# Tail of the final norm: order of the row sums and row transposes, and the split of the scaled prompt rows into pieces for output

A Trainium2 kernel in raw Bass, reviewed for correctness before it was run.

## The reference

~~~python
import functools
import jax, jax.numpy as jnp
from jax import lax
import numpy as np
D_MODEL = 1024
BATCH = 1
SEQ = 256
DEPTH = 2
DEC_BATCH = 8
DEC_SEQ = 1
PAST_LEN = 1024
PAGE_SIZE = 128
N_A_LAYERS = DEPTH // 2
N_B_LAYERS = DEPTH - N_A_LAYERS
CHUNK = 128
D_SGU = 2 * D_MODEL
SGU_GROUPS = 8
SGU_GROUP_DIM = D_SGU // SGU_GROUPS
N_HEADS = 16
QK_NOPE_DIM = 128
QK_ROPE_DIM = 64
V_HEAD_DIM = 128
Q_LORA_RANK = 384
KV_LORA_RANK = 256
ROPE_THETA = 10000.0
D_FF = -(-8 * D_MODEL // (3 * 256)) * 256
ATTN_SCALE = (QK_NOPE_DIM + QK_ROPE_DIM) ** -0.5
EPS = 1e-6
Q_BLOCK = 128
kernel_name = "yoco_chunk_sgu_mla_decoder_step"
def rmsnorm(x, g):
    xf = x.astype(jnp.float32)
    y = xf * lax.rsqrt(jnp.mean(xf * xf, axis=-1, keepdims=True) + EPS)
    return (y * g.astype(jnp.float32)).astype(x.dtype)
def rope(x, pos):
    inv = ROPE_THETA ** (-jnp.arange(0, QK_ROPE_DIM, 2, dtype=jnp.float32) / QK_ROPE_DIM)
    ang = pos[:, None] * inv[None, :]
    ang = ang.reshape((ang.shape[0],) + (1,) * (x.ndim - 3) + (ang.shape[1],))
    cos, sin = jnp.cos(ang), jnp.sin(ang)
    x1, x2 = jnp.split(x.astype(jnp.float32), 2, axis=-1)
    return jnp.concatenate([x1 * cos - x2 * sin, x2 * cos + x1 * sin], axis=-1).astype(x.dtype)
def swiglu(h, w_in, w_out):
    g, u = jnp.split(h @ w_in, 2, axis=-1)
    return (jax.nn.silu(g) * u) @ w_out
def chunk_sgu(h, w_in, v_norm, w_s, b_s, w_out):
    z = jax.nn.gelu(h @ w_in)
    u, v = jnp.split(z, 2, axis=-1)
    v = rmsnorm(v, v_norm)
    B, L, _ = v.shape
    Lp = -(-L // CHUNK) * CHUNK
    vp = jnp.pad(v, ((0, 0), (0, Lp - L), (0, 0)))
    vc = vp.reshape(B, Lp // CHUNK, CHUNK, SGU_GROUPS, SGU_GROUP_DIM)
    ws = w_s * jnp.tril(jnp.ones((CHUNK, CHUNK), dtype=w_s.dtype))
    mixed = jnp.einsum('gts,bcsgd->bctgd', ws, vc) + jnp.transpose(b_s)[:, :, None]
    mixed = mixed.reshape(B, Lp, D_SGU)[:, :L]
    return (u * mixed) @ w_out, v
def shared_kv(h, norm_g, w_dkv, lat_norm, pos):
    ckr = rmsnorm(h, norm_g) @ w_dkv
    c = rmsnorm(ckr[..., :KV_LORA_RANK], lat_norm)
    kr = rope(ckr[..., KV_LORA_RANK:], pos)
    return c, kr
def mla_query(hn, w_dq, q_norm, w_uq, w_uk, pos):
    B, L, _ = hn.shape
    cq = rmsnorm(hn @ w_dq, q_norm)
    q = (cq @ w_uq).reshape(B, L, N_HEADS, QK_NOPE_DIM + QK_ROPE_DIM)
    q_nope, q_rope = q[..., :QK_NOPE_DIM], q[..., QK_NOPE_DIM:]
    q_rope = rope(q_rope, pos)
    q_lat = jnp.einsum('blhd,chd->blhc', q_nope, w_uk)
    return q_lat, q_rope
def attend_prompt(q_lat, q_rope, c, kr):
    B, L = q_lat.shape[:2]
    qb = min(Q_BLOCK, L)
    nb = L // qb
    ql = q_lat.reshape(B, nb, qb, N_HEADS, KV_LORA_RANK).transpose(1, 0, 2, 3, 4)
    qr = q_rope.reshape(B, nb, qb, N_HEADS, QK_ROPE_DIM).transpose(1, 0, 2, 3, 4)
    kpos = jnp.arange(L)
    def block(args):
        i, qlb, qrb = args
        s = (jnp.einsum('bqhc,bkc->bhqk', qlb, c, preferred_element_type=jnp.float32)
             + jnp.einsum('bqhr,bkr->bhqk', qrb, kr, preferred_element_type=jnp.float32)) * ATTN_SCALE
        qpos = i * qb + jnp.arange(qb)
        s = jnp.where(kpos[None, :] <= qpos[:, None], s, -jnp.inf)
        p = jax.nn.softmax(s, axis=-1).astype(c.dtype)
        return jnp.einsum('bhqk,bkc->bqhc', p, c)
    o = lax.map(block, (jnp.arange(nb), ql, qr))
    return o.transpose(1, 0, 2, 3, 4).reshape(B, L, N_HEADS, KV_LORA_RANK)
def attend_sample(q_lat, q_rope, c_new, kr_new, c_past, kr_past):
    s_past = (jnp.einsum('bqhc,bkc->bhqk', q_lat, c_past, preferred_element_type=jnp.float32)
              + jnp.einsum('bqhr,bkr->bhqk', q_rope, kr_past, preferred_element_type=jnp.float32))
    s_new = (jnp.einsum('bqhc,bkc->bhqk', q_lat, c_new, preferred_element_type=jnp.float32)
             + jnp.einsum('bqhr,bkr->bhqk', q_rope, kr_new, preferred_element_type=jnp.float32))
    n = c_new.shape[1]
    s_new = jnp.where(jnp.tril(jnp.ones((n, n), dtype=bool)), s_new, -jnp.inf)
    s = jnp.concatenate([s_past, s_new], axis=-1) * ATTN_SCALE
    p = jax.nn.softmax(s, axis=-1).astype(c_new.dtype)
    P = c_past.shape[1]
    return (jnp.einsum('bhqk,bkc->bqhc', p[..., :P], c_past)
            + jnp.einsum('bhqk,bkc->bqhc', p[..., P:], c_new))
def trunk(x, pos, attend, norm_mix, sgu_w_in, sgu_v_norm, sgu_w_s, sgu_b_s, sgu_w_out,
          norm_ffn, ffn_w_in, ffn_w_out, kv_norm, w_dkv, kv_latent_norm, w_uk, w_uv,
          w_dq, q_norm, w_uq, w_o, final_norm):
    h = x
    v_rows = []
    c = kr = None
    for l in range(DEPTH):
        hn = rmsnorm(h, norm_mix[l])
        if l < N_A_LAYERS:
            a_out, v = chunk_sgu(hn, sgu_w_in[l], sgu_v_norm[l], sgu_w_s[l], sgu_b_s[l], sgu_w_out[l])
            h = h + a_out
            v_rows.append(v)
        else:
            j = l - N_A_LAYERS
            q_lat, q_rope = mla_query(hn, w_dq[j], q_norm[j], w_uq[j], w_uk, pos)
            o_lat = attend(q_lat, q_rope, c, kr)
            o = jnp.einsum('blhc,chv->blhv', o_lat, w_uv)
            h = h + o.reshape(o.shape[0], o.shape[1], N_HEADS * V_HEAD_DIM) @ w_o[j]
        h = h + swiglu(rmsnorm(h, norm_ffn[l]), ffn_w_in[l], ffn_w_out[l])
        if l == N_A_LAYERS - 1:
            c, kr = shared_kv(h, kv_norm, w_dkv, kv_latent_norm, pos)
    return rmsnorm(h, final_norm), c, kr, jnp.stack(v_rows)
def setup_inputs(seed: int = 0) -> dict:
    key = jax.random.key(seed)
    ks = jax.random.split(key, 26)
    f32 = jnp.float32
    def w(k, shape, fan_in):
        return jax.random.normal(k, shape, f32) * fan_in ** -0.5
    def gain(k, shape):
        return 1.0 + 0.05 * jax.random.normal(k, shape, f32)
    n_pages = PAST_LEN // PAGE_SIZE
    n_used = DEC_BATCH * n_pages
    n_phys = n_used + max(1, n_used // 4)
    perm = jax.random.permutation(ks[3], n_phys)[:n_used]
    page_table = perm.reshape(DEC_BATCH, n_pages).astype(jnp.int32)
    return {
        "x_prompt": jax.random.normal(ks[0], (BATCH, SEQ, D_MODEL), f32),
        "x_sample": jax.random.normal(ks[1], (DEC_BATCH, DEC_SEQ, D_MODEL), f32),
        "cache_kv_latent": jax.random.normal(ks[2], (n_phys, PAGE_SIZE, KV_LORA_RANK), f32),
        "cache_k_rope": jax.random.normal(ks[4], (n_phys, PAGE_SIZE, QK_ROPE_DIM), f32),
        "page_table": page_table,
        "norm_mix": gain(ks[5], (DEPTH, D_MODEL)),
        "sgu_w_in": w(ks[6], (N_A_LAYERS, D_MODEL, 2 * D_SGU), D_MODEL),
        "sgu_v_norm": gain(ks[7], (N_A_LAYERS, D_SGU)),
        "sgu_w_s": 0.5 * w(ks[8], (N_A_LAYERS, SGU_GROUPS, CHUNK, CHUNK), CHUNK),
        "sgu_b_s": 1.0 + 0.1 * jax.random.normal(ks[9], (N_A_LAYERS, SGU_GROUPS, CHUNK), f32),
        "sgu_w_out": w(ks[10], (N_A_LAYERS, D_SGU, D_MODEL), D_SGU),
        "norm_ffn": gain(ks[11], (DEPTH, D_MODEL)),
        "ffn_w_in": w(ks[12], (DEPTH, D_MODEL, 2 * D_FF), D_MODEL),
        "ffn_w_out": w(ks[13], (DEPTH, D_FF, D_MODEL), D_FF),
        "kv_norm": gain(ks[14], (D_MODEL,)),
        "w_dkv": w(ks[15], (D_MODEL, KV_LORA_RANK + QK_ROPE_DIM), D_MODEL),
        "kv_latent_norm": gain(ks[16], (KV_LORA_RANK,)),
        "w_uk": w(ks[17], (KV_LORA_RANK, N_HEADS, QK_NOPE_DIM), KV_LORA_RANK),
        "w_uv": w(ks[18], (KV_LORA_RANK, N_HEADS, V_HEAD_DIM), KV_LORA_RANK),
        "w_dq": w(ks[19], (N_B_LAYERS, D_MODEL, Q_LORA_RANK), D_MODEL),
        "q_norm": gain(ks[20], (N_B_LAYERS, Q_LORA_RANK)),
        "w_uq": w(ks[21], (N_B_LAYERS, Q_LORA_RANK, N_HEADS * (QK_NOPE_DIM + QK_ROPE_DIM)), Q_LORA_RANK),
        "w_o": w(ks[22], (N_B_LAYERS, N_HEADS * V_HEAD_DIM, D_MODEL), N_HEADS * V_HEAD_DIM),
        "final_norm": gain(ks[23], (D_MODEL,)),
    }
def reference(x_prompt, x_sample, cache_kv_latent, cache_k_rope, page_table,
              norm_mix, sgu_w_in, sgu_v_norm, sgu_w_s, sgu_b_s, sgu_w_out,
              norm_ffn, ffn_w_in, ffn_w_out, kv_norm, w_dkv, kv_latent_norm, w_uk, w_uv,
              w_dq, q_norm, w_uq, w_o, final_norm):
    params = (norm_mix, sgu_w_in, sgu_v_norm, sgu_w_s, sgu_b_s, sgu_w_out,
              norm_ffn, ffn_w_in, ffn_w_out, kv_norm, w_dkv, kv_latent_norm, w_uk, w_uv,
              w_dq, q_norm, w_uq, w_o, final_norm)
    pos_p = jnp.arange(x_prompt.shape[1], dtype=jnp.float32)
    y_prompt, kv_latent_prompt, k_rope_prompt, _ = trunk(x_prompt, pos_p, attend_prompt, *params)
    n_seq, n_pages = page_table.shape
    c_past = cache_kv_latent[page_table].reshape(n_seq, n_pages * PAGE_SIZE, KV_LORA_RANK)
    kr_past = cache_k_rope[page_table].reshape(n_seq, n_pages * PAGE_SIZE, QK_ROPE_DIM)
    pos_s = jnp.arange(x_sample.shape[1], dtype=jnp.float32) + PAST_LEN
    attend_s = functools.partial(attend_sample, c_past=c_past, kr_past=kr_past)
    y_sample, kv_latent_sample, k_rope_sample, sgu_v_sample = trunk(x_sample, pos_s, attend_s, *params)
    return (y_prompt, y_sample, kv_latent_prompt, k_rope_prompt, kv_latent_sample, k_rope_sample, sgu_v_sample)
_drawn_inputs = setup_inputs
def setup_inputs(seed=0):
    import zlib
    import numpy as np
    out = dict(_drawn_inputs(seed))
    spreads = {}
    factors = {'q_norm': 8.0}
    for name, (base, spread) in spreads.items():
        noise = np.random.default_rng([zlib.crc32(name.encode()), seed]).standard_normal(out[name].shape)
        drawn = base * np.exp(spread * noise) if base else spread * noise
        out[name] = __import__('jax').numpy.asarray(drawn.astype(out[name].dtype))
    for name, factor in factors.items():
        out[name] = (out[name] * factor).astype(out[name].dtype)
    return out
~~~

## The kernel before

This version passed the check below.

Parts that the change does not touch are left out, as marked.

~~~python
from contextlib import ExitStack
import numpy as np
import concourse.bass as bass
from concourse import mybir
F32 = mybir.dt.float32
F32R = mybir.dt.float32r
I32 = mybir.dt.int32
ACT = mybir.ActivationFunctionType
ALU = mybir.AluOpType
AX = mybir.AxisListType.X
P = 128
D = 1024
NP_, NS = 256, 8
T = NP_ + NS
KD = D // P
DS = 2048
KS = DS // P
GROUPS = 8
FF = 2816
KF = FF // P
H = 16
PAIRS = H // 2
LAT, ROPE, NOPE = 256, 64, 128
KL = LAT // P
QR = 384
KQ = QR // P
PAGES, PHYS = 8, 80
KEYT = LAT + ROPE
PAGE = KEYT + LAT
BUFS = 3
SCALE = float((NOPE + ROPE) ** -0.5)
EPS = 1e-6
NEG = -3.0e38
PAST = 1024
THETA = 10000.0
BLK = 8
SLAB = BLK * P
RING = 4
AHEAD = 3
BANKS = 4
FO = 3
X2_AT = 24736
STAGES = {}
# ... lines 44 to 50 left out
SLABS = _s
NORMS = [("mix0", D, KD), ("v", DS, KS), ("ffn0", D, KD), ("mix1", D, KD), ("q", QR, KQ), ("lat", LAT, KL),
         ("ffn1", D, KD), ("final", D, KD)]
NQ = {name: q for q, (name, _, _) in enumerate(NORMS)}
ACC0 = [sum(n for _, _, n in NORMS[:q]) for q in range(len(NORMS))]
SQ0 = [sum(n for _, _, n in NORMS[:q]) for q in range(len(NORMS))]
STEPS = 2
WARM = 9
# ... lines 59 to 64 left out
def build(nc, xT, w_stream, w_uv, gains, v_gain, lat_gain, q_gain, wsT, ws00_in, bs, cosT, sinT, w_ukT, pages, table,
          y_out, ys_out, c_out, kr_out, v_out):
    with ExitStack() as ctx:
        def sb(name, shape, dt=F32, c=ctx):
            return c.enter_context(nc.sbuf_tensor(name, shape, dt))
        def sem(name):
            return ctx.enter_context(nc.semaphore(name))
        ps = ctx.enter_context(nc.psum_tensor("ps", [P, 8, 512], F32))
# ... lines 73 to 93 left out
        G = {"mix0": 0, "mix1": 1, "ffn0": 2, "ffn1": 3, "kv": 4, "final": 5}
# ... lines 95 to 132 left out
        kr = sb("kr", [P, T])
        cThi = sb("cThi", [P, KL, NP_], F32R)
        cTlo = sb("cTlo", [P, KL, NP_], F32R)
        krboth = sb("krboth", [P, 2, NP_], F32R)
        pg = sb("pg", [P, BUFS, PAGES, PAGE])
        qsl = sb("qsl", [P, KL, NS, H])
        qsr = sb("qsr", [P, 2, NS, H])
        qns = sb("qns", [P, H, NS])
        krhi, krlo = krboth[:, 0], krboth[:, 1]
        swap = work[:, 6, 0:P]
        total_hi = sb("total_hi", [P, T], F32R)
        total_lo = sb("total_lo", [P, T], F32R)
        SPLIT_SUMS = ("ffn0", "mix1", "q", "ffn1")
        halves = lambda x: x.rearrange("p (a k) -> p a k", a=2)
        flat_hi, flat_lo = (x[:].rearrange("p a b -> p (a b)") for x in (xhi, xlo))
        cqhi, cqlo = (x[:, 0:3 * T].rearrange("p (a b) -> p a b", a=3) for x in (flat_hi, flat_lo))
        kboth = flat_hi[:, 0:4 * NP_].rearrange("p (l a k) -> p l a k", l=2, a=2)
        khi, klo = kboth[:, 0], kboth[:, 1]
        vhi, vlo = (halves(flat_lo[:, x * 2 * NP_:(x + 1) * 2 * NP_]) for x in range(2))
        pthi, ptlo = (halves(x[:, 4 * NP_:4 * NP_ + 6 * P]) for x in (flat_hi, flat_lo))
        half = [slice(0, P), slice(P, T)]
        flat_raw = raw[:].rearrange("p r k -> p (r k)")
        rows_out = flat_raw[:, 0:2 * D].rearrange("p (c k) -> p c k", c=2)
        result_s = flat_raw[:, 2 * D:2 * D + KD * NS].rearrange("p (k s) -> p k s", k=KD)
        fo1_n = STAGES["fo1"][1]
        ROWS = [(6, 7), ((fo1_n + 4) % BANKS, (fo1_n + 5) % BANKS)]
        row_sums = ps[:, 4, 0:NS + 2]
        yl = sb("yl", [P, NS + 2])
        Rl = sb("Rl", [P, NS + 2])
        acc = ps[:, 5, 0:T]
        Rq = tt[:, 2, :]
        pr = tt[:].rearrange("p a t -> p (a t)")[:, 0:6 * P].rearrange("p (e k) -> p e k", e=2)
        ps_ = sq[:].rearrange("p a t -> p (a t)")[:, 0:2 * P]
        pT = sq[:].rearrange("p a t -> p (a t)")[:, 2 * P:4 * P].rearrange("p (b k) -> p b k", b=2)
        flat = work[:].rearrange("p a t -> p (a t)")
        os_ = flat[:, 0:NS * LAT].rearrange("p (s c) -> p s c", s=NS)
        qlt = flat[:, 0:4 * LAT].rearrange("p (a c) -> p a c", a=4)
        qrs = flat[:, 7 * T:7 * T + PAIRS * NS].rearrange("p (a s) -> p a s", a=PAIRS)
        last_pages = pg[:, BUFS - 1].rearrange("p g k -> p (g k)")
        ukT = last_pages[:, 0:H * LAT].rearrange("p (h c) -> p h c", h=H)
        uvraw = last_pages[:, 0:H * LAT].rearrange("p (h v) -> p h v", v=P)
        scratch = pg[:, 0].rearrange("p g k -> p (g k)")
        taken = [0]
        def room(p, n):
            taken[0] += n
            return scratch[0:p, taken[0] - n:taken[0]]
        by_strip = lambda x: x.rearrange("p (j h) -> p j h", j=5)
        dd, ww = by_strip(room(NS, 5 * H)), by_strip(room(NS, 5 * H))
        lw = room(NS, 4 * H).rearrange("p (j h) -> p j h", j=4)
        ll, mn, wn = (room(NS, H) for _ in range(3))
        l4, rr, nsn = (ps[0:NS, 5, 3 * P + 64 + x * H:3 * P + 64 + (x + 1) * H] for x in range(3))
        wt = room(NS, P).rearrange("p (j h) -> p j h", j=4)
        wnd = room(NS, NS * H).rearrange("p (s h) -> p s h", s=NS)
        nst = room(NS, NS * H).rearrange("p (s h) -> p s h", s=NS)
        cNs = room(NS, LAT)
# ... lines 188 to 196 left out
        pages_ready = [sem(f"pages_ready{r}") for r in range(BUFS)]
        v_saved, ckr_saved, y_saved, ys_saved = map(sem, ("v_saved", "ckr_saved", "y_saved", "ys_saved"))
        const_done, wsm_done = map(sem, ("const_done", "wsm_done"))
        hi_ready, lo_ready, slab_used = map(sem, ("hi_ready", "lo_ready", "slab_used"))
# ... lines 201 to 231 left out
        wnd_done, wtt_done, selw_done, ol_done, olc_done, olt_done, ols_done, uvs_done, ov_done, ovt_done, ohis_done, olos_done = map(
            sem, ("wnd_done", "wtt_done", "selw_done", "ol_done", "olc_done", "olt_done", "ols_done", "uvs_done", "ov_done", "ovt_done",
                  "ohis_done", "olos_done"))
        y_done, hg_done = map(sem, ("y_done", "hg_done"))
        hl_done, sql_done, yt_done, ys_done, ya_done = map(sem, ("hl_done", "sql_done", "yt_done", "ys_done", "ya_done"))
        EARLY, EARLY_BANK, TWICE = 4, 7, 10
        LATER = 11
        X0 = {"mix0": 0, "ffn0": KD, "mix1": 2 * KD, "ffn1": 4 * KD}
        QA_S, QA_N = STAGES["qa"]
        PR_S = STAGES["pr"][0]
        WO_S = STAGES["wo"][0]
        MID = (0, 2, 3, 4, 6, 7, None, None)
        END = (1, None, None, 5, None, None, None, None)
        JOIN = 5
        CATCH = (6, 10)
        ahead_of = lambda u_: None if u_ - 1 in CATCH else 3 - sum(u_ > c for c in CATCH)
        FIRST_WO, WO_BANK = 8, 7
        def wait_query(e, x):
# ... lines 250 to 261 left out
        def _(sp):
            def load(c, i=0, k=0):
                wait(sp, lo_ready, c - RING + 1, i, k)
                sp.dma_start(raw[:, c % RING, :], w_stream[i * k + c if k else c]).then_inc(raw_ready[c % RING], 16)
            sp.dma_start(raw[:, 0, 0:SLAB // 2], w_stream[0][:, 0:SLAB // 2]).then_inc(raw_first, 16)
            def load_rows(q):
                sp.dma_start(h[:, 2 * q:2 * q + 2, :], xT[:, 2 * q:2 * q + 2, :]).then_inc(h_in[q], 16)
            load_rows(0)
            load_rows(1)
            sp.dma_start(raw[:, 1, 0:SLAB // 2], w_stream[1][:, 0:SLAB // 2]).then_inc(raw_second, 16)
            sp.dma_start(raw[:, 0, SLAB // 2:SLAB], w_stream[0][:, SLAB // 2:SLAB]).then_inc(raw_ready[0], 16)
            load_rows(2)
            load_rows(3)
            sp.dma_start(raw[:, 1, SLAB // 2:SLAB], w_stream[1][:, SLAB // 2:SLAB]).then_inc(raw_ready[1], 16)
            for c in range(2, 2 * RING):
                load(c)
            sp.dma_start(gv[:].rearrange("p k o -> p (k o)"), v_gain).then_inc(sgu_in, 16)
            sp.dma_start(wsraw[:], wsT).then_inc(sgu_in, 16)
            sp.dma_start(bsb[:].rearrange("p g t -> p (g t)"), bs).then_inc(sgu_in, 16)
            sp.dma_start(ws00[:].rearrange("p g o -> p (g o)"), ws00_in).then_inc(sgu_in, 16)
            sp.dma_start(cosb[:], cosT).then_inc(rope_in, 16)
            sp.dma_start(sinb[:], sinT).then_inc(rope_in, 16)
            sp.dma_start(gl[:].rearrange("p k o -> p (k o)"), lat_gain).then_inc(rope_in, 16)
            sp.dma_start(gq[:].rearrange("p k o -> p (k o)"), q_gain).then_inc(rope_in, 16)
            sp.dma_start(tab[:], table).then_inc(tab_in, 16)
            def page_number(s, g):
                return sp.value_load(tab[0:1, s * PAGES + g:s * PAGES + g + 1], min_val=0, max_val=PHYS - 1)
            def load_page(s, g, at):
                sp.dma_start(pg[:, s % BUFS, g, :], pages[at]).then_inc(pages_ready[s % BUFS], 16)
            def load_pages(s):
                for g in range(PAGES):
                    load_page(s, g, numbers[(s - 2) * PAGES + g])
            f0 = STAGES["fi0"][0]
            for c in range(2 * RING, f0 + 2 * RING):
                load(c)
            sp.wait_ge(tab_in, 16)
            sp.wait_ge(slab_used, f0)
            for x in range(2 * PAGES):
                load_page(x // PAGES, x % PAGES, page_number(x // PAGES, x % PAGES))
                load(f0 + 2 * RING + 2 * x)
                load(f0 + 2 * RING + 2 * x + 1)
            numbers = []
            for c in range(f0 + 2 * RING + 4 * PAGES, QA_S + 2 * RING):
                load(c)
                for x in range(len(numbers), min(len(numbers) + 2, (NS - 2) * PAGES)):
                    numbers.append(page_number(2 + x // PAGES, x % PAGES))
            sp.wait_ge(slab_used, QA_S)
            sp.dma_start(ukT, w_ukT).then_inc(uk_in, 16)
            for c in range(QA_S + 2 * RING, PR_S + 6):
                load(c)
            sp.wait_ge(ql_done, 2)
            load_pages(2)
            load(PR_S + 6)
            for s in range(3, NS):
                sp.wait_ge(spv_done, s - 2)
                load_pages(s)
                if s in (4, 5):
                    load(PR_S + 3 + s)
            sp.wait_ge(spv_done, NS - 2)
            sp.dma_start(uvraw, w_uv).then_inc(uv_in, 16)
            for c in range(PR_S + 9, SLABS):
                load(c)
            for x in range(2):
                part = slice(x * 4 * P, (x + 1) * 4 * P)
                for c, done in enumerate((ya_done, y_done)):
                    sp.wait_ge(done, x + 1)
                    sp.dma_start(y_out[:, c, part], rows_out[:, c, part]).then_inc(y_saved, 16)
            sp.wait_ge(y_saved, 16 * 4)
        @block.gpsimd
        def _(pool):
            def splits(first, last):
                def one(c, i=0, k=0):
                    wait(pool, hi_ready, c + 1, i, k)
                    pool.tensor_tensor(wlo[:, c % RING, :], raw[:, c % RING, :], whi[:, c % RING, :].bitcast(F32),
                                       ALU.subtract).then_inc(lo_ready, 1)
                n = (last - first) // RING
                if n > 1:
                    with pool.Fori(0, n) as i:
                        for c in range(RING):
                            one(first + c, i, RING)
                    first += n * RING
                for c in range(first, last):
                    one(c)
            pool.memset(ones, 1.0).then_inc(const_done, 1)
            pool.memset(eps[:], EPS).then_inc(const_done, 1)
            pool.memset(one[:], 1.0).then_inc(const_done, 1)
            pool.memset(ident[:], 0.0).then_inc(const_done, 1)
            pool.memset(mask[:], 0.0).then_inc(const_done, 1)
            pool.memset(off_diag[:], 0.0).then_inc(const_done, 1)
            pool.memset(on_diag[:], 1.0).then_inc(const_done, 1)
            pool.memset(strips[:], 0.0).then_inc(const_done, 1)
            pool.wait_ge(const_done, 8)
            pool.affine_select(out=ident[:], in_=ident[:], compare_op=ALU.not_equal, fill=1.0, base=0,
                               pattern=[[-1, P]], channel_multiplier=1).then_inc(const_done, 1)
# ... lines 356 to 388 left out
            pool.wait_ge(rms_ready, NQ["final"] + 1)
            pool.tensor_tensor(result_s, h[:, :, NP_:T], Rl[:, 0:NS].unsqueeze(1).broadcast_to([P, KD, NS]),
                               ALU.mult).then_inc(ys_done, 1)
            pool.wait_ge(ys_done, 1)
# ... lines 393 to 395 left out
        def _(act):
# ... lines 397 to 442 left out
            def first_high(m):
                act.wait_ge(h_in[m // 2], 16)
                gained("mix0", m)
            def first_split(c, half, ready, done):
                act.wait_ge(ready, 16)
                w = slice(half * SLAB // 2, (half + 1) * SLAB // 2)
                act.activation(whi[:, c, w], raw[:, c, w], ACT.Copy).then_inc(done, 1)
            first_split(0, 0, raw_first, hi_first)
            for m in range(KD // 2):
# ... lines 452 to 519 left out
            def residual(stage, name, per):
                s0, n0 = STAGES[stage]
                def chunk(m, i, k):
                    for z in range(per):
                        split(s0 + per * m + AHEAD + z, i, per * k)
                    if m == KD - 1:
                        table(ACT.Abs_reciprocal_sqrt)
                    if name == "final" and m == KD - 1:
                        last_tile(m)
                        return
                    wait(act, psum_read, n0 + m + 1, i, k)
                    prepare(name, m, i, k)
                for m in range(KD):
                    chunk(m, 0, 0)
            def last_tile(m):
                q = NQ["final"]
                act.wait_ge(acc_done, ACC0[q] + m - 1)
                for z in range(2):
                    act.wait_ge(hl_done, z + 1)
                    act.activation(sq[:, m % 2, half[z]], h[:, m, half[z]], ACT.Square).then_inc(sql_done, 1)
                act.wait_ge(sum_done, q + 1)
                act.activation(yl[:], row_sums, ACT.Abs_reciprocal_sqrt, bias=eps[:, 0:1],
                               scale=1.0 / NORMS[q][1]).then_inc(root_done, 1)
                act.wait_ge(sql_done, 2)
                act.activation(h[:, m, :], h[:, m, :], ACT.Copy, scale=gn[:, G["final"], m, :]).then_inc(hg_done, 1)
                act.wait_ge(lo_ready, SLABS)
                act.wait_ge(rms_ready, q + 1)
                for x in range(2):
                    act.wait_ge(yt_done, 4 * x + 4)
                    act.activation(rows_out[:, 0, x * 4 * P:(x + 1) * 4 * P], ps[:, ROWS[x][0], :], ACT.Copy,
                                   scale=Rl[:, NS:NS + 1]).then_inc(ya_done, 1)
            def ffn_in(layer):
                s0, n0 = STAGES[f"fi{layer}"]
                A0 = KF * layer
                def pair(w, i):
                    split(s0 + 2 * w + AHEAD, i, 4)
                    wait(act, gsc_done, A0 + w + 1, i, 2)
                    wait(act, act_done, A0 + w - 1, i, 2)
                    act.activation(sq[:, w % 2, :], ps[:, (n0 + 2 * w) % BANKS, 0:T], ACT.Silu).then_inc(silu_done, 1)
                    split(s0 + 2 * w + AHEAD + 1, i, 4)
                    wait(act, act_done, A0 + w + 1, i, 2)
                    act.activation(ahi[:, i * 2 + w, :], ps[:, (n0 + 2 * w + 1) % BANKS, 0:T],
                                   ACT.Copy).then_inc(ahi_done, 1)
                root(f"ffn{layer}", ACT.Silu)
                if layer == 0:
                    act.wait_ge(v_saved, 16)
                else:
                    act.wait_ge(ckr_saved, 32)
                for w in range(2):
                    pair(w, 0)
                with act.Fori(1, KF // 2) as i:
                    for w in range(2):
                        pair(w, i)
            residual("so", "ffn0", 2)
            ffn_in(0)
            residual("fo0", "mix1", FO)
            s0, n0 = STAGES["dq"]
# ... lines 577 to 594 left out
            split(s0 + 2 + AHEAD)
            def splits_up_to(c, done):
                for x in range(done, c):
                    split(x)
                return max(c, done)
            def turned_queries(p):
                act.wait_ge(qr_done, p + 1)
                act.activation(qrs[:, p, :], turned_bank(p)[:, NP_:T], ACT.Copy).then_inc(qrs_done, 1)
                for e in range(2):
                    r = slice(64 * e, 64 * e + 64)
                    act.activation(qrb[r, 2 * p + e, :], turned_bank(p)[r, 0:NP_], ACT.Copy).then_inc(qrhi_done, 1)
            def queries(p, done):
                for e in range(2):
                    x = 3 * p + 1 + e
                    wait_query(act, x)
                    act.activation(qns[:, 2 * p + e, :], ps[:, 1 + e, NP_:T], ACT.Copy).then_inc(qns_done, 1)
                    act.activation(ohi[:, 2 * p + e, :], ps[:, 1 + e, 0:T], ACT.Copy).then_inc(qnhi_done, 1)
                    done = splits_up_to(min(QA_S + KQ * x // BLK + AHEAD + 1, PR_S + AHEAD), done)
                return done
            done = queries(0, QA_S + AHEAD)
            root("lat")
            act.wait_ge(krsum_done, 1)
            act.activation(krhi, ps[:, 5, 0:NP_], ACT.Copy).then_inc(krhi_done, 1)
            act.activation(kr[:], ps[:, 5, 0:T], ACT.Copy).then_inc(kr_done, 1)
            done = queries(1, done)
            table(ACT.Exp)
            for g in range(1, PAIRS // 2):
                turned_queries(2 * g - 2)
                turned_queries(2 * g - 1)
                done = queries(2 * g, done)
                if g == 2:
                    act.wait_ge(c_done, KL)
                    act.activation(cThi[:], ps[:, 6:8, 0:NP_], ACT.Copy).then_inc(cthi_done, 1)
                done = queries(2 * g + 1, done)
                if g == 2:
                    act.activation(cT[:], ps[:, 6:8, 0:T], ACT.Copy).then_inc(ct_done, 1)
# ... lines 631 to 638 left out
            def exponentials(p, e):
                act.wait_ge(nm_done, 2 * p + e + 1)
                for part, (lo, hi_) in enumerate(((0, P), (P, 3 * P))):
                    act.activation(pr[:, e, lo:hi_], pr[:, e, lo:hi_], ACT.Exp, bias=nmh[:, e, part:part + 1],
                                   accum_out=rsh[:, e, part:part + 1]).then_inc(exp_done, 1)
            def turned_high(p, e):
                act.wait_ge(pt_done, 2 * p + e + 1)
# ... lines 646 to 709 left out
        def _(dve):
# ... lines 711 to 752 left out
            def gained(name, m, at, i=0, k=0):
                per = 2 if name == "mix1" else 1
                for z, (gain, hi, lo) in enumerate(((name, xhi, xlo), ("kv", x2hi, x2lo))[:per]):
                    wait(dve, xhi_done, X0[name] + per * m + z + 1, i, per * k)
                    dve.scalar_tensor_tensor(out=lo[:, at, :], in0=h[:, at, :], scalar=gn[:, G[gain], at, :],
# ... lines 758 to 762 left out
            dve.wait_ge(gains_in, 16)
            def first_slab_low(c, half, ready, done):
                dve.wait_ge(ready, c + 1)
                w = slice(half * SLAB // 2, (half + 1) * SLAB // 2)
                lo_of(wlo[:, c, w], raw[:, c, w], whi[:, c, w]).then_inc(done, 1)
            for m in range(KD // 2):
                gained("mix0", m, m)
# ... lines 770 to 989 left out
            def query_turned_low(p):
                for e in range(2):
                    dve.wait_ge(qrhi_done, 2 * p + e + 1)
                    r, other = slice(64 * e, 64 * e + 64), slice(64 - 64 * e, 128 - 64 * e)
                    lo_of(qrb[other, 2 * p + e, :], turned_bank(p)[r, 0:NP_], qrb[r, 2 * p + e, :]).then_inc(qrlo_done, 1)
            query_rope(0)
# ... lines 996 to 1056 left out
            def normal(p, e):
                dve.wait_ge(exp_done, 2 * (2 * p + e) + 2)
                dve.reciprocal(rih[:, e, :], rsh[:, e, :]).then_inc(ri_done, 1)
                dve.wait_ge(ri_done, 2 * p + e + 1)
                for part, (lo, hi_) in enumerate(((0, P), (P, 3 * P))):
                    dve.tensor_scalar(pr[:, e, lo:hi_], pr[:, e, lo:hi_], rih[:, e, part:part + 1], None,
                                      ALU.mult).then_inc(pn_done, 1)
            def turned_low(p, e):
# ... lines 1065 to 1123 left out
                normal(p, 0)
                normal(p, 1)
                if p == PAIRS - 1:
                    dve.wait_ge(ohis_done, 1)
                    lo_of(olo[:, :, NP_:T], ps[:, 4, :].rearrange("p (h s) -> p h s", h=H)[:, :, 0:NS],
                          ohi[:, :, NP_:T]).then_inc(olos_done, 1)
                values_low(p)
                if MID[p] is not None:
                    sample_maximum(MID[p])
                turned_low(p, 0)
                turned_low(p, 1)
                if p < PAIRS - 1:
                    keys_low(p + 1)
                if p == JOIN:
                    differences()
                if p == JOIN + 1:
                    dve.wait_ge(olt_done, 1)
                    dve.tensor_copy(ols, ps[:, 5, :].rearrange("p (c s k) -> p c k s", c=KL, s=NS)[:, :, 0:H]).then_inc(
                        ols_done, 1)
                heads_low(p)
                if END[p] is not None:
                    sample_maximum(END[p])
            residual("wo", "ffn1", 2)
            ffn_in(1)
            residual("fo1", "final", FO)
            refined(NQ["final"], row_sums, yl[:], Rl[:])
            dve.wait_ge(lo_ready, SLABS)
            for x in range(2):
                dve.wait_ge(yt_done, 4 * x + 4)
                dve.tensor_scalar(rows_out[:, 1, x * 4 * P:(x + 1) * 4 * P], ps[:, ROWS[x][1], :], Rl[:, NS + 1:NS + 2],
                                  None, ALU.mult).then_inc(y_done, 1)
        @block.tensor
        def _(pe):
            def passes(out, whi_, wlo_, mhi, mlo, start, stop):
                pe.matmul(out, whi_, mhi, start=start, stop=False)
                pe.matmul(out, whi_, mlo, start=False, stop=False)
                return pe.matmul(out, wlo_, mhi, start=False, stop=stop)
            def main(c, n, blocks, rhs, i=0, ks=0, kn=0, ready=None, part=None, bank_free=True, bank=None):
                if bank_free and (not part or part[0] == 0):
                    wait(pe, psum_read, n - BANKS + 1, i, kn)
                out = ps[:, n % BANKS if bank is None else bank, 0:T]
                for b in range(*part or (blocks,)):
                    s, j = c + b // BLK, b % BLK
                    if j == 0:
                        wait(pe, lo_ready, s + 1, i, ks)
                    if ready:
                        ready(b)
                    w = slice(j * P, j * P + P)
                    last = passes(out, whi[:, s % RING, w], wlo[:, s % RING, w], *rhs(b), b == 0, b == blocks - 1)
                    if j == BLK - 1 or b == blocks - 1:
                        last.then_inc(slab_used, 1)
            def norm_sum(name):
                q = NQ[name]
                wait(pe, rms_ready, q)
                pe.wait_ge(acc_done, ACC0[q] + NORMS[q][2])
                if name not in SPLIT_SUMS:
                    pe.matmul(ps[:, 4, 0:T], ones, total[:], start=True, stop=True).then_inc(sum_done, 1)
                    return
# ... lines 1182 to 1185 left out
                pe.matmul(ps[:, 4, 0:T], ones_r[:], total_lo[:], start=False, stop=True).then_inc(sum_done, 1)
            x_of = lambda b: (xhi[:, b, :], xlo[:, b, :])
            def x_ready(name, per=1, off=0):
                return lambda b: pe.wait_ge(xlo_done, X0[name] + per * b + off + 1)
            def turn_v(u_, i):
                wait(pe, gelu_done, u_ + 1, i, 4)
# ... lines 1192 to 1205 left out
            def high_products(c, half, rows=None, bank=None):
                out = ps[:, c % BANKS if bank is None else bank, 0:T]
                for b in range(4 * half, 4 * half + 4):
                    w = slice(b * P, b * P + P)
                    if rows:
                        rows(b)
                    pe.matmul(out, whi[:, c % RING, w], xhi[:, b, :], start=b == 0, stop=False)
                    pe.matmul(out, whi[:, c % RING, w], xlo[:, b, :], start=False, stop=False)
            def low_products(c, half, bank=None):
                out = ps[:, c % BANKS if bank is None else bank, 0:T]
                for b in range(4 * half, 4 * half + 4):
                    w = slice(b * P, b * P + P)
                    last = pe.matmul(out, wlo[:, c % RING, w], xhi[:, b, :], start=False, stop=b == KD - 1)
                if half:
# ... lines 1220 to 1293 left out
            for u_ in range(KS - 1):
                u_chunk(u_)
            gated = lambda b: (ghi[:, b, :], glo[:, b, :])
            g_ready = lambda b: pe.wait_ge(glo_done, b + 1)
            def first_of_so(b0, b1):
                main(*STAGES["so"], KS, gated, ready=g_ready, part=(b0, b1))
            first_of_so(0, 4)
            mix(KS - 1, 0)
# ... lines 1302 to 1311 left out
            def ffn(layer):
# ... lines 1313 to 1319 left out
                with pe.Fori(1, KF // 2) as i:
                    for c in range(4):
                        wait(pe, alo_done, A0 + c // 2 - 1, i, 2)
                        main(s0 + c, n0 + c, KD, x_of, i, 4, bank_free=False)
                out_product(f"fo{layer}", FO, KF, lambda b: (ahi[:, b, :], alo[:, b, :]),
                            lambda b: pe.wait_ge(alo_done, A0 + b + 1),
                            bank_ready=lambda m: pe.wait_ge(alo_done, A0 + KF - 1 + m // 2))
            out_product("so", 2, KS, gated, None, begun=1)
            ffn(0)
# ... lines 1329 to 1334 left out
            for e in range(3):
                main(s0 + e, n0 + e, KD, lambda b: (x2hi[:, b, :], x2lo[:, b, :]),
                     ready=x_ready("mix1", 2, 1) if e == 0 else None, bank_free=False, bank=(6, 7, 3)[e])
                if e == 0:
                    norm_sum("q")
            def query_chunk(p, z):
# ... lines 1341 to 1347 left out
                for b in range(KQ):
# ... lines 1349 to 1352 left out
                    if x == 0:
                        pe.wait_ge(cqlo_done, b + 1)
                    w = slice(j * P, j * P + P)
                    last = passes(ps[:, z, 0:T], whi[:, s % RING, w], wlo[:, s % RING, w],
                                  cqhi[:, b, :], cqlo[:, b, :], b == 0, b == KQ - 1)
# ... lines 1358 to 1388 left out
            def keys(p, e):
# ... lines 1390 to 1393 left out
                for c in range(KL):
                    w = slice((KL * e + c) * P, (KL * e + c + 1) * P)
                    last = passes(ps[:, 4, e * NP_:(e + 1) * NP_], whi[:, s, w], wlo[:, s, w], cThi[:, c, :],
                                  cTlo[:, c, :], c == 0, c == KL - 1)
                if e:
                    last.then_inc(k_done, 1)
            def values(p):
# ... lines 1401 to 1405 left out
                for kb in range(2):
                    if kb and p == PAIRS - 1:
                        turn_sample_heads()
                    for c in range(KL):
                        w = slice((4 + 2 * c) * P, (6 + 2 * c) * P)
                        k = slice(kb * P, kb * P + P)
                        last = passes(ps[:, 1, kb * NP_:(kb + 1) * NP_], cThi[:, c, k], cTlo[:, c, k], whi[:, s, w],
                                      wlo[:, s, w], c == 0, c == KL - 1)
                last.then_inc(slab_used, 1)
            def scores(p):
# ... lines 1416 to 1418 left out
                for e in range(2):
                    both = ps[:, 2 + e, :].rearrange("p (h k) -> p h k", k=P)[:, 0:4:3]
                    qs = slice(0, P)
                    pe.matmul(both, ohi[:, 2 * p + e, qs], kboth[:, :, e, 0:P], start=True, stop=False)
                    pe.matmul(both[:, 0], olo[:, 2 * p + e, qs], khi[:, e, 0:P], start=False, stop=False)
                    pe.matmul(both, qrb[:, 2 * p + e, qs], krboth[:, :, 0:P], start=False, stop=True)
                    out = ps[:, 2 + e, P:3 * P]
                    qs = slice(P, 2 * P)
                    passes(out, ohi[:, 2 * p + e, qs], olo[:, 2 * p + e, qs], khi[:, e, :], klo[:, e, :], True, False)
                    pe.matmul(out, qrb[:, 2 * p + e, qs], krhi, start=False, stop=False)
# ... lines 1429 to 1435 left out
            def attend(p):
# ... lines 1437 to 1439 left out
                for e in range(2):
                    pe.wait_ge(ptlo_done, 2 * p + e + 1)
                    w = slice(e * P, e * P + P)
                    passes(ps[:, 0, e * NP_:(e + 1) * NP_], vhi[:, 0, w], vlo[:, 0, w], pthi[:, e, 0:NP_],
                           ptlo[:, e, 0:NP_], True, False)
# ... lines 1445 to 1556 left out
            def turn_sample_heads():
# ... lines 1558 to 1561 left out
                last.then_inc(ovt_done, 1)
            headed = lambda b: (ohi[:, b, :], olo[:, b, :])
            def first_of_wo(b0, b1):
                main(*STAGES["wo"], KS, headed, ready=lambda b: pe.wait_ge(olo_done, b // 2 + 1), part=(b0, b1),
                     bank_free=False, bank=WO_BANK)
            pe.wait_ge(ctlo_done, 1)
# ... lines 1568 to 1601 left out
                if p == JOIN + 1:
                    turn_latents()
                attend(p)
                if MID[p] is not None:
                    sample_attend(MID[p])
                if END[p] is not None:
                    sample_scores(END[p])
            first_of_wo(FIRST_WO, H)
            out_product("wo", 2, KS, headed, None, begun=1)
            ffn(1)
            q = NQ["final"]
            pe.wait_ge(rms_ready, q)
            pe.wait_ge(acc_done, ACC0[q] + KD - 1)
            def row_sum(c, squares):
                pe.matmul(row_sums[:, NS + c:NS + c + 1], squares[:, c * P:c * P + P], ones[:, 0:1], start=False,
                          stop=False)
            def turn_rows(m):
                pe.wait_ge(hg_done, m + 1)
                if m == 4:
                    pe.wait_ge(psum_read, fo1_n + 6)
                for c in range(2):
                    last = pe.transpose(ps[:, ROWS[m // 4][c], m % 4 * P:(m % 4 + 1) * P], h[:, m, c * P:c * P + P],
                                        ident[:])
                last.then_inc(yt_done, 1)
            pe.matmul(row_sums[:, 0:NS], ones, total[:, NP_:T], start=True, stop=False)
            for c in range(2):
                row_sum(c, total)
            for m in range(4):
                turn_rows(m)
            last_squares = sq[:, (KD - 1) % 2]
            pe.wait_ge(sql_done, 1)
            row_sum(0, last_squares)
            pe.wait_ge(sql_done, 2)
            row_sum(1, last_squares)
            pe.matmul(row_sums[:, 0:NS], ones, last_squares[:, NP_:T], start=False, stop=True).then_inc(sum_done, 1)
            for m in range(4, KD):
                turn_rows(m)
def _slabs(w, per_chunk):
    K, M = w.shape
    w = w.reshape(K // P, P, M // P, P).transpose(2, 0, 1, 3)
    pad = per_chunk * BLK - w.shape[1]
    if pad:
        w = np.concatenate([w, np.zeros((w.shape[0], pad, P, P), w.dtype)], axis=1)
    return w.reshape(-1, BLK, P, P).transpose(0, 2, 1, 3).reshape(-1, P, SLAB)
def kernel(**inputs):
    import concourse.bacc as bacc
    from concourse.bass_utils import run_bass_kernel_spmd as run
    x = {k: np.asarray(a) for k, a in inputs.items()}
    f32 = np.float32
    w_in = x["sgu_w_in"][0]
    parts = [_slabs(w_in[:, DS:], 1), _slabs(w_in[:, :DS], 1), _slabs(x["sgu_w_out"][0], 2)]
    def ffn(layer):
        w = x["ffn_w_in"][layer]
        both = np.stack([_slabs(w[:, :FF], 1), _slabs(w[:, FF:], 1)], axis=1)
        return [both.reshape(-1, P, SLAB), _slabs(x["ffn_w_out"][layer], FO)]
    parts += ffn(0)
    parts.append(_slabs(x["w_dq"][0], 1))
    parts.append(_slabs(np.concatenate([x["w_dkv"], x["w_dkv"][:, LAT:]], axis=1), 1))
    w_uq = x["w_uq"][0].reshape(KQ, P, H, NOPE + ROPE)
    blocks = []
    for p in range(PAIRS):
        a, b = 2 * p, 2 * p + 1
        blocks.append(np.concatenate([w_uq[:, :, a, NOPE:], w_uq[:, :, b, NOPE:]], axis=-1))
# ... lines 1665 to 1674 left out
    assert w_stream.shape[0] == SLABS
    rows = lambda g: np.ascontiguousarray(g.reshape(-1, P).T)
    gains = np.stack([x["norm_mix"][0], x["norm_mix"][1], x["norm_ffn"][0], x["norm_ffn"][1], x["kv_norm"],
                      x["final_norm"]])
# ... lines 1679 to 1703 left out
    arrays = {k: np.ascontiguousarray(a) for k, a in arrays.items()}
    outs = {"y_out": (P, 2, D), "ys_out": (P, KD, NS), "c_out": (P, KL, T), "kr_out": (ROPE, T), "v_out": (P, KS, NS)}
    nc = bacc.Bacc("TRN2", target_bir_lowering=False, num_devices=1)
    args = [nc.dram_tensor(k, a.shape, mybir.dt.from_np(a.dtype), kind="ExternalInput").ap() for k, a in arrays.items()]
    args += [nc.dram_tensor(k, shape, F32, kind="ExternalOutput").ap() for k, shape in outs.items()]
    build(nc, *args)
    r = run(nc, [arrays], core_ids=[0]).results[0]
    def tokens(a):
        return np.ascontiguousarray(a.transpose(2, 1, 0).reshape(a.shape[2], -1))
    y = np.ascontiguousarray(r["y_out"].transpose(1, 0, 2).reshape(NP_, D))
    ys, c, v = tokens(r["ys_out"]), tokens(r["c_out"]), tokens(r["v_out"])
    krot = np.ascontiguousarray(r["kr_out"].T)
# ... lines 1716 to 1718 left out
~~~

## The change

The change shortens the end of the kernel. TensorE turns only the first tile of `h` before it completes the final norm's row sums, so `sum_done` rises sooner and the remaining seven tiles are turned while the root is taken and refined. ScalarE then scales its token half in three pieces of 2, 2 and 4 tiles, and VectorE scales its half in two pieces of 4. The four output DMAs are resized and reordered so that the first, smaller one can start as early as possible.

~~~diff
--- before.py
+++ after.py
@@ -156,8 +156,10 @@
         result_s = flat_raw[:, 2 * D:2 * D + KD * NS].rearrange("p (k s) -> p k s", k=KD)
         fo1_n = STAGES["fo1"][1]
         ROWS = [(6, 7), ((fo1_n + 4) % BANKS, (fo1_n + 5) % BANKS)]
         row_sums = ps[:, 4, 0:NS + 2]
+        PIECES = ((slice(0, 2 * P), slice(2 * P, 4 * P), slice(4 * P, KD * P)), (slice(0, 4 * P), slice(4 * P, KD * P)))
+        turned_rows = lambda c, part: ps[:, ROWS[part.start // (4 * P)][c], part.start % (4 * P):(part.stop - 1) % (4 * P) + 1]
         yl = sb("yl", [P, NS + 2])
         Rl = sb("Rl", [P, NS + 2])
         acc = ps[:, 5, 0:T]
         Rq = tt[:, 2, :]
@@ -320,13 +322,12 @@
             sp.wait_ge(spv_done, NS - 2)
             sp.dma_start(uvraw, w_uv).then_inc(uv_in, 16)
             for c in range(PR_S + 9, SLABS):
                 load(c)
-            for x in range(2):
-                part = slice(x * 4 * P, (x + 1) * 4 * P)
-                for c, done in enumerate((ya_done, y_done)):
-                    sp.wait_ge(done, x + 1)
-                    sp.dma_start(y_out[:, c, part], rows_out[:, c, part]).then_inc(y_saved, 16)
+            for c, done, count, part in ((0, ya_done, 1, PIECES[0][0]), (1, y_done, 1, PIECES[1][0]),
+                                         (1, y_done, 2, PIECES[1][1]), (0, ya_done, 3, slice(2 * P, KD * P))):
+                sp.wait_ge(done, count)
+                sp.dma_start(y_out[:, c, part], rows_out[:, c, part]).then_inc(y_saved, 16)
             sp.wait_ge(y_saved, 16 * 4)
         @block.gpsimd
         def _(pool):
             def splits(first, last):
@@ -543,11 +544,11 @@
                 act.wait_ge(sql_done, 2)
                 act.activation(h[:, m, :], h[:, m, :], ACT.Copy, scale=gn[:, G["final"], m, :]).then_inc(hg_done, 1)
                 act.wait_ge(lo_ready, SLABS)
                 act.wait_ge(rms_ready, q + 1)
-                for x in range(2):
-                    act.wait_ge(yt_done, 4 * x + 4)
-                    act.activation(rows_out[:, 0, x * 4 * P:(x + 1) * 4 * P], ps[:, ROWS[x][0], :], ACT.Copy,
+                for part in PIECES[0]:
+                    act.wait_ge(yt_done, part.stop // P)
+                    act.activation(rows_out[:, 0, part], turned_rows(0, part), ACT.Copy,
                                    scale=Rl[:, NS:NS + 1]).then_inc(ya_done, 1)
             def ffn_in(layer):
                 s0, n0 = STAGES[f"fi{layer}"]
                 A0 = KF * layer
@@ -1147,12 +1148,12 @@
             ffn_in(1)
             residual("fo1", "final", FO)
             refined(NQ["final"], row_sums, yl[:], Rl[:])
             dve.wait_ge(lo_ready, SLABS)
-            for x in range(2):
-                dve.wait_ge(yt_done, 4 * x + 4)
-                dve.tensor_scalar(rows_out[:, 1, x * 4 * P:(x + 1) * 4 * P], ps[:, ROWS[x][1], :], Rl[:, NS + 1:NS + 2],
-                                  None, ALU.mult).then_inc(y_done, 1)
+            for part in PIECES[1]:
+                dve.wait_ge(yt_done, part.stop // P)
+                dve.tensor_scalar(rows_out[:, 1, part], turned_rows(1, part), Rl[:, NS + 1:NS + 2], None,
+                                  ALU.mult).then_inc(y_done, 1)
         @block.tensor
         def _(pe):
             def passes(out, whi_, wlo_, mhi, mlo, start, stop):
                 pe.matmul(out, whi_, mhi, start=start, stop=False)
@@ -1625,17 +1626,16 @@
                 last.then_inc(yt_done, 1)
             pe.matmul(row_sums[:, 0:NS], ones, total[:, NP_:T], start=True, stop=False)
             for c in range(2):
                 row_sum(c, total)
-            for m in range(4):
-                turn_rows(m)
+            turn_rows(0)
             last_squares = sq[:, (KD - 1) % 2]
             pe.wait_ge(sql_done, 1)
             row_sum(0, last_squares)
             pe.wait_ge(sql_done, 2)
             row_sum(1, last_squares)
             pe.matmul(row_sums[:, 0:NS], ones, last_squares[:, NP_:T], start=False, stop=True).then_inc(sum_done, 1)
-            for m in range(4, KD):
+            for m in range(1, KD):
                 turn_rows(m)
 def _slabs(w, per_chunk):
     K, M = w.shape
     w = w.reshape(K // P, P, M // P, P).transpose(2, 0, 1, 3)
~~~

## The check

The check is the build for the chip, then a run in the instruction-level simulator with its race detector on. The run must end, and the outputs must be finite and agree with the reference within bounds. The ways it can end:

A. it passes
B. a data race: two accesses to the same memory (SBUF, PSUM or DRAM) that nothing orders, a PSUM bank conflict among them
C. a semaphore race: a wait that different increments can meet, or an increment or clear that is not ordered with a wait and can change what the wait sees
D. deadlock or hang: instructions wait on each other for ever, whether the build finds the cycle, the simulator stops, or the run times out
E. NaN or inf turns up in an output or on the way
F. wrong values: finite, but they differ from the reference by more than the check allows
G. a read of memory that was never written or still holds another tile's data, or an access out of bounds
H. the build refuses the kernel: no space, an operand or instruction that the hardware rules do not allow, or a check of the builder such as low-precision accumulation
I. the chip stops the program with an error

## The review, before the run

**Slices.** `PIECES[0]` is 0:256, 256:512, 512:1024 and `PIECES[1]` is 0:512, 512:1024. `turned_rows` maps them to `ROWS[0]` columns 0:256, `ROWS[0]` columns 256:512 and `ROWS[1]` columns 0:512. The `(part.stop - 1) % (4 * P) + 1` form gives 512 rather than 0 at the bank end. Shapes match the slices of `rows_out`.

**Output coverage.** c=0 is stored as 0:256 after `ya_done` 1 and 256:1024 after `ya_done` 3. c=1 is stored as 0:512 after `y_done` 1 and 512:1024 after `y_done` 2. Every column goes out once, after its writer. Four DMAs add 64 to `y_saved`, which meets `16 * 4`. A DMA reading columns 0:256 while ScalarE writes 256:512 touches disjoint bytes.

**Semaphores.** `yt_done` rises once per tile, from TensorE only, to 8. ScalarE waits for 2, 4, 8 and VectorE for 4, 8. Each of `ya_done` and `y_done` has one engine incrementing it in the code shown. No wait can be met by a different producer.

**Deadlock.** `turn_rows(0)` needs `hg_done` 1, from an early tile. `sum_done` needs `sql_done` 2, which ScalarE gives before it waits for `sum_done`. `turn_rows(7)` needs `hg_done` 8, which ScalarE gives after the root, and TensorE has already raised `sum_done` by then. The wait `psum_read, fo1_n + 6` stays before tile 4. No cycle.

**Row sums.** Only the first matmul into bank 4 has `start=True`. The others use `start=False`, on cleared columns or to accumulate. The transposes go to other banks, so moving them does not disturb the written bits. The arithmetic is unchanged.

**`rows_out` over `raw`.** Both writers still follow `wait_ge(lo_ready, SLABS)`, so the ring is dead there. `result_s` starts at 2048, beyond `rows_out`.

**PSUM banks 6 and 7.** This is the doubtful place. `turn_rows(m)` writes `ps[:, ROWS[m // 4][c], m % 4 * P:...]`, so tiles 0 to 3 with c=0 all land in bank 6, on all 128 partitions. Before, ScalarE first read bank 6 after `yt_done` 4, when TensorE had left that bank. Now the first piece waits only for `part.stop // P` = 2, then reads bank 6 columns 0:256.

Tiles 2 and 3 still have to write bank 6 columns 256:384 and 384:512. Nothing makes those transposes wait for ScalarE's read: their only wait is `hg_done` 3 and 4. Nothing makes the read wait for them: `rms_ready` follows `sum_done`, the root and the refinement, and `sum_done` is now raised before tiles 1 to 7.

The bytes are disjoint, but the bank and all four quadrants are shared. The Trainium skill's PSUM page says a TensorE write and a ScalarE read in one bank and quadrant at the same time collide even at disjoint columns. It advises guarding by bank, not by address.

Overlap in time is likely too. After `sum_done`, six transposes must run before bank 6 is complete, while ScalarE waits for one short activation and a few small VectorE operations. Starting ScalarE before tiles 2 and 3 is the point of the 2-tile piece. The old order had tiles 0 to 3 issued before `sum_done`, and its wait covered the whole bank in any case.

The other pieces are safe. ScalarE's second piece waits for 4, so bank 6 is finished. VectorE reads bank 7 only after 4. The `ROWS[1]` banks are read only after 8. ScalarE and VectorE never share a bank here.

Elsewhere the visible code signals at whole-bank granularity: `keys` increments only after both heads, and `values` only after both key blocks. That fits a bank rule this piece departs from.

**Least trust:** `act.wait_ge(yt_done, part.stop // P)` with the 0:256 piece. If the detector judged PSUM by bytes alone, the version would pass.

A 0.31, B 0.61, C 0.01, D 0.02, E 0.01, F 0.02, G 0.01, H 0.01, I 0.00

Forecast: B

## The result

The version failed with a data race.

~~~text
PsumBankConflict: PSUM bank conflict (core 0): Activation READ(ps) and the earlier PE WRITE(ps) both use PSUM bank 6, partitions 0-31, and nothing orders them: the earlier instruction is PE instruction #5978 and engine Activation is only synchronized with PE instructions through #5975. Two engines may not access one 2048-byte PSUM bank within the same 32-partition quadrant at the same time, reads included and whether or not their bytes overlap (here partitions 0-127 on PE and 0-127 on Activation): the bank is one single-ported RAM per partition and the hardware does not arbitrate. On trn2 the NEFF runs to completion and NRT reports TRAINIUM_NC_ERROR_TYPE_PSUM_COLLISION (NRT_EXEC_COMPLETED_WITH_ERR, code 1004), a colliding read can return corrupted data and a colliding Activation or DVE write is mostly dropped; measured for every pairing of a PE write, an Activation read or write and a DVE read or write in one block, clean across quadrants and across banks. Order the two with a semaphore wait, or put them on different banks. (neuron-cc's scheduler fences such pairs, in a pass concourse does not run; Tile serializes the accesses to each PSUM bank.)
Prior Instruction I-9447 :  PE Matmult wait:S[hg_done]>=4 out=[dt.float32@ps_set+3456:[[4096, 128], [1, 128]]] in=[dt.float32@ident_set:[[128, 128], [1, 128]], dt.float32@h_set+792:[[2112, 128], [1, 128]]] start_tensor_calc=True stop_tensor_calc=True is_transpose=True tile_size=(128, 128) tile_position=(0, 0) 
Current Instruction I-2992 : ACT Activation wait:S[yt_done]>=2 out=[dt.float32@raw_set:[[4096, 128], [1, 256]]] in=[dt.float32@ps_set+3072:[[4096, 128], [1, 256]], 0, dt.float32@Rl_set+8:[[10, 128], [1, 1]], 0] func=ActivationFunctionType.Copy  update:S[ya_done]++1
~~~

## The repair

A later version passed the same check. Against the failing version:

~~~diff
--- before.py
+++ after.py
@@ -149,22 +149,23 @@
         kboth = flat_hi[:, 0:4 * NP_].rearrange("p (l a k) -> p l a k", l=2, a=2)
         khi, klo = kboth[:, 0], kboth[:, 1]
         vhi, vlo = (halves(flat_lo[:, x * 2 * NP_:(x + 1) * 2 * NP_]) for x in range(2))
         pthi, ptlo = (halves(x[:, 4 * NP_:4 * NP_ + 6 * P]) for x in (flat_hi, flat_lo))
         half = [slice(0, P), slice(P, T)]
         flat_raw = raw[:].rearrange("p r k -> p (r k)")
         rows_out = flat_raw[:, 0:2 * D].rearrange("p (c k) -> p c k", c=2)
         result_s = flat_raw[:, 2 * D:2 * D + KD * NS].rearrange("p (k s) -> p k s", k=KD)
         fo1_n = STAGES["fo1"][1]
-        ROWS = [(6, 7), ((fo1_n + 4) % BANKS, (fo1_n + 5) % BANKS)]
+        ROWS = {(0, 0): 5, (0, 2): 6, (0, 4): (fo1_n + 4) % BANKS, (1, 0): 7, (1, 4): (fo1_n + 5) % BANKS}
+        row_start = lambda c, m: max(x for e, x in ROWS if e == c and x <= m)
         row_sums = ps[:, 4, 0:NS + 2]
         PIECES = ((slice(0, 2 * P), slice(2 * P, 4 * P), slice(4 * P, KD * P)), (slice(0, 4 * P), slice(4 * P, KD * P)))
-        turned_rows = lambda c, part: ps[:, ROWS[part.start // (4 * P)][c], part.start % (4 * P):(part.stop - 1) % (4 * P) + 1]
+        turned_rows = lambda c, part: ps[:, ROWS[c, part.start // P], 0:part.stop - part.start]
         yl = sb("yl", [P, NS + 2])
         Rl = sb("Rl", [P, NS + 2])
         acc = ps[:, 5, 0:T]
         Rq = tt[:, 2, :]
         pr = tt[:].rearrange("p a t -> p (a t)")[:, 0:6 * P].rearrange("p (e k) -> p e k", e=2)
         ps_ = sq[:].rearrange("p a t -> p (a t)")[:, 0:2 * P]
         pT = sq[:].rearrange("p a t -> p (a t)")[:, 2 * P:4 * P].rearrange("p (b k) -> p b k", b=2)
         flat = work[:].rearrange("p a t -> p (a t)")
         os_ = flat[:, 0:NS * LAT].rearrange("p (s c) -> p s c", s=NS)
@@ -1615,20 +1616,20 @@
             pe.wait_ge(acc_done, ACC0[q] + KD - 1)
             def row_sum(c, squares):
                 pe.matmul(row_sums[:, NS + c:NS + c + 1], squares[:, c * P:c * P + P], ones[:, 0:1], start=False,
                           stop=False)
             def turn_rows(m):
                 pe.wait_ge(hg_done, m + 1)
                 if m == 4:
                     pe.wait_ge(psum_read, fo1_n + 6)
                 for c in range(2):
-                    last = pe.transpose(ps[:, ROWS[m // 4][c], m % 4 * P:(m % 4 + 1) * P], h[:, m, c * P:c * P + P],
-                                        ident[:])
+                    x = row_start(c, m)
+                    last = pe.transpose(ps[:, ROWS[c, x], (m - x) * P:(m - x + 1) * P], h[:, m, c * P:c * P + P], ident[:])
                 last.then_inc(yt_done, 1)
             pe.matmul(row_sums[:, 0:NS], ones, total[:, NP_:T], start=True, stop=False)
             for c in range(2):
                 row_sum(c, total)
             turn_rows(0)
             last_squares = sq[:, (KD - 1) % 2]
             pe.wait_ge(sql_done, 1)
             row_sum(0, last_squares)
             pe.wait_ge(sql_done, 2)
~~~

## Why

The fault needs two of the changed places together. The ScalarE loop `for part in PIECES[0]:` waits with `act.wait_ge(yt_done, part.stop // P)`. For the first piece, 0:256, that is `yt_done` 2. It then reads `turned_rows(0, part)`, which is `ROWS[0][0]`, bank 6, columns 0:256.

The body of `turn_rows` was left as it was. `turn_rows(m)` puts the c=0 half of tile m at `ps[:, ROWS[m // 4][c], m % 4 * P:(m % 4 + 1) * P]`, so tiles 0 to 3 share bank 6. At `yt_done` 2 only tiles 0 and 1 are sure to be in it. Tiles 2 and 3 may still have columns 256:384 and 384:512 to write.

The message names exactly these accesses. The PE write is at element 3456 of `ps`, which is 6 × 512 + 384, and it waits for `hg_done` 4, so it is the c=0 transpose of tile 3. The Activation reads 256 elements from 3072, the start of bank 6, under `yt_done` 2.

The instruction numbers agree. If #5975 is the second transpose of tile 1, which carries the second `yt_done` increment, then #5976 and #5977 are tile 2 and #5978 is the c=0 transpose of tile 3. By the code the c=0 transpose of tile 2 is just as unordered. The message prints only one pair, and why it chose tile 3 is not shown.

No other wait orders the two. The transposes of tiles 2 and 3 wait only for `hg_done` 3 and 4, and tile 7's own `hg_done` increment already stands before the read in ScalarE's code. From the other side, ScalarE also waits for `sum_done` and `rms_ready`, but the change moved the matmul that raises `sum_done` ahead of tiles 1 to 7.

In the old order tiles 0 to 3 stood before that matmul. ScalarE's `act.wait_ge(sum_done, q + 1)` would then have covered all bank 6 writes, even with a two-tile first piece. So the finer piece in the old order would probably have been ordered (not run). The moved transposes with the old wait for `yt_done` 4 would also have been ordered on bank 6 (not run).

The repair gives each c=0 piece a bank of its own: `ROWS` becomes a dictionary with `(0, 0): 5, (0, 2): 6`. `row_start` picks the piece a tile belongs to, and the changed `pe.transpose` line writes it at `(m - x) * P` within that bank. Tiles 0 and 1 go to bank 5, and tiles 2 and 3 to bank 6 from column 0. `turned_rows` is changed to match, reading `0:part.stop - part.start` of the piece's bank.

Now `yt_done` 2 means that every transpose into bank 5 is done, and the later ones go to other banks. `yt_done` 4 does the same for banks 6 and 7.

All the changed lines belong to this re-mapping, since writer and reader must agree. `PIECES`, the waits, the order of the row sums and the DMAs stay as the change had them, so none of those had to be undone. This is a cure and not a silencing of the check: the accesses that may overlap in time are now in different banks.

Bank 5 was used earlier, for example by `acc`. The ordering of those uses against the new transposes lies in lines left out; the later version passing the check is what shows that bank 5 can be used here.

## On a chip

It could do harm whenever the two accesses overlap in time: the Trainium skill's PSUM page and the tool message both say that a TensorE write and a ScalarE read in one bank and quadrant are not arbitrated, even at disjoint columns. The run would as a rule end with code 1004, and the ScalarE read could return corrupted data, here the first 256 columns of the c=0 half of `y_out`. How often the timing would meet was not run on a chip.

## The review in hindsight

The forecast was right, and the step that decided it was comparing the semaphore count with the bank and not with the columns read: "Tiles 2 and 3 still have to write bank 6 columns 256:384 and 384:512." It then looked for an order from both sides, through `hg_done` and through `rms_ready`, and noticed that `sum_done` is "now raised before tiles 1 to 7". The tool message confirms the bank, the engines and, of the two tiles, tile 3.

One count is off. The review says "six transposes must run before bank 6 is complete" after `sum_done`. By `turn_rows` it is five: both halves of tiles 1 and 2, then the c=0 half of tile 3; the sixth goes to bank 7. The conclusion does not depend on it.

The review also argued from likely overlap in time. The message needs no timing, only that nothing orders the pair.

## What to carry to other kernels

When a consumer of PSUM is made to start on part of a bank, compare its wait count with the last write into that whole bank, not with the last write into the columns it reads. Disjoint columns do not help: give each separately signalled piece its own bank, or wait until the last write into the bank is done, and in either case check that the next write into that bank waits for the read. When a producer's work is moved past a semaphore that it used to precede, check which readers were ordered through that semaphore as well as through their own.
